# A change to a kernel

A Trainium2 kernel in raw Bass for eight cores. Each change is traced through the code before it is run; then its result is given, and at the end why.

## The inputs

From the reference program:

~~~python
D_MODEL = 2048
BATCH = 4
SEQ = 4096
DEPTH = 1
HEAD_DIM = 128
N_Q_HEADS = 8
N_KV_HEADS = 2
GQA_GROUP = N_Q_HEADS // N_KV_HEADS
ATTN_WIDTH = N_Q_HEADS * HEAD_DIM
KV_WIDTH = N_KV_HEADS * HEAD_DIM
CONV_WIDTH = D_MODEL - ATTN_WIDTH
CONV_GROUPS = 8
MIX_WIDTH = ATTN_WIDTH + CONV_WIDTH
CONV_K = 3
GRID_W = 64
Q_BLOCK = 128
ROPE_THETA = 10000.0
ROPE_AXIS_DIM = HEAD_DIM // 2
EPS = 1e-6
SPLIT_SIZES = (ATTN_WIDTH, KV_WIDTH, KV_WIDTH, ATTN_WIDTH,
               CONV_WIDTH, CONV_WIDTH, CONV_WIDTH, CONV_WIDTH)
IN_PROJ_WIDTH = sum(SPLIT_SIZES)
kernel_name = "hymba_gqa_axialrope_shortconv_block"
def setup_inputs(seed: int = 0) -> dict:
    key = jax.random.key(seed)
    ks = jax.random.split(key, 10)
    f32 = jnp.float32
    x = jax.random.normal(ks[0], (BATCH, SEQ, D_MODEL), f32)
    norm_in = 1.0 + 0.02 * jax.random.normal(ks[1], (DEPTH, D_MODEL), f32)
    w_in = jax.random.normal(ks[2], (DEPTH, D_MODEL, IN_PROJ_WIDTH), f32) * D_MODEL ** -0.5
    q_norm = 1.0 + 0.02 * jax.random.normal(ks[3], (DEPTH, HEAD_DIM), f32)
    k_norm = 1.0 + 0.02 * jax.random.normal(ks[4], (DEPTH, HEAD_DIM), f32)
    conv_w = jax.random.normal(ks[5], (DEPTH, CONV_K, CONV_WIDTH), f32) * CONV_K ** -0.5
    conv_b = 0.02 * jax.random.normal(ks[6], (DEPTH, CONV_WIDTH), f32)
    w_out = jax.random.normal(ks[7], (DEPTH, MIX_WIDTH, D_MODEL), f32) * MIX_WIDTH ** -0.5
    norm_final = 1.0 + 0.02 * jax.random.normal(ks[8], (D_MODEL,), f32)
    return {"x": x, "norm_in": norm_in, "w_in": w_in, "q_norm": q_norm, "k_norm": k_norm,
            "conv_w": conv_w, "conv_b": conv_b, "w_out": w_out, "norm_final": norm_final}
~~~

## The kernel

This version passes the check below. Parts that the changes do not touch are left out, as marked.

~~~python
import contextlib
import numpy as np
import concourse.bass as bass
import concourse.mybir as mybir
from concourse.bass_utils import run_bass_kernel_spmd
F32 = mybir.dt.float32
BF16 = mybir.dt.bfloat16
AF = mybir.ActivationFunctionType
ALU = mybir.AluOpType
AX = mybir.AxisListType
D = 2048
S = 4096
# ... lines 13 to 15 left out
KC = 16
OWN = 2048
NOT = OWN // 128
NKT = S // 128
NFR = NKT + 1
HALO = 0
NPAIR = NKT // 2
NQB = 4
# ... lines 24 to 26 left out
EPS = 1e-6
OFF_Q, OFF_K, OFF_V, OFF_GA, OFF_CB, OFF_CC, OFF_CX, OFF_GC = 0, 1024, 1280, 1536, 2560, 3584, 4608, 5632
SQ128 = float(np.sqrt(128.0))
# ... lines 30 to 37 left out
CONV += [(30, 0), (30, 1), (30, 2), (31, 0), (31, 1), (31, 2), (30, 3), (31, 3)]
CONV_AT = {slot: n for n, slot in enumerate(CONV)}
NCONV = len(CONV)
S1_COUNT = {4: 1, 5: 1, 17: 2, 18: 2, 19: 2}
# ... lines 42 to 47 stand in the diff
    return wi % 4 if wi < 8 else wi % 2
def w_load_no(wi):
    return wi // 4 + 1 if wi < 8 else 3 + (wi - 8) // 2
def w_prev(wi):
# ... lines 52 to 81 left out
    return len([1 for wi, b in CONV[:n] if wi % 4 == kind])
def build_program():
    nc = bass.Bass("TRN2", target_bir_lowering=False)
    def din(name, shape, dt=F32):
# ... lines 86 to 91 stand in the diff
    wga_d = din("wga", [NQH, 128, 2048])
# ... lines 93 to 98 stand in the diff
    convb_d = din("convb", [128, 8])
    gfin_d = din("gfin", [128, D])
    tabk_d = din("tabk", [NPAIR, 128, 2, 2, 64])
    tabq_d = din("tabq", [NQB, 128, 4, 2, 64])
    ident_d = din("ident", [128, 128])
    y = nc.dram_tensor("y", [OWN, D], F32, kind="ExternalOutput").ap()
    def sb(name, shape, dt=F32):
        return nc.alloc_sbuf_tensor(name, list(shape), dt)
    KT = sb("KT", [128, 2, S], BF16)
    V1 = sb("V1", [128, 2, NKT, 130], BF16)
    HN = sb("HN", [128, NQB, KC, 512], BF16)
    HH = sb("HH", [128, KC, 2], BF16)
    MIX = sb("MIX", [128, KC, OWN], BF16)
    PG = sb("PG", [128, 4, 1024], BF16)
    GT = sb("GT", [128, 2, 512], F32)
    OGQ = sb("OGQ", [128, 2, 512], BF16)
    QT0 = sb("QT0", [128, 512], BF16)
    WQA = sb("WQA", [128, 2, 2048], BF16)
    WR = sb("WR", [128, 2, 2048], BF16)
    U = sb("U", [128, OWN + 2], F32)
    QN = sb("QN", [128, 512], F32)
    RA = sb("RA", [128, 2, 256], F32)
    QB = sb("QB", [128, 4, 128], BF16)
# ... lines 122 to 124 left out
    IDENT = sb("IDENT", [128, 128], BF16)
    SMALL = sb("SMALL", [128, 62], F32)
    PS = nc.alloc_psum_tensor("PS", [128, 8, 512], F32)
    RSC, RS4 = SMALL[:, 0:4], SMALL[:, 4:12]
    RL = SMALL[:, 12:20]
# ... lines 130 to 134 left out
    XS01 = flat_f32(MIX[:, 0:4, :])
    XS = [XS01[:, 0:2048], XS01[:, 2048:4096], flat_f32(WQA[:, :, :])]
    XH = flat_f32(PG[:, :, :])
    HNB = [MIX[:, 4, :], MIX[:, 5, :]]
# ... lines 139 to 146 stand in the diff
    GK = QT0[:, 0:256].bitcast(F32)
    PT = [PG[:, i, :].rearrange("p (a b) -> p a b", a=2) for i in range(3)]
    GATE = [GT[:, 0, :], PG[:, 3, :].bitcast(F32)]
    TC = GT[:, 1, :]
    WQ = WQA[:, 0, :].rearrange("p (k c) -> p k c", k=KC)
    WGA = WQA[:, 1, :].rearrange("p (k c) -> p k c", k=KC)
    WCF = [WR[:, 0, :], WR[:, 1, :], MIX[:, 6, :], MIX[:, 7, :]]
    WC = [w.rearrange("p (k c) -> p k c", k=KC) for w in WCF]
    V0 = V1[:, 0, :, :].rearrange("p a b -> p (a b)")
    WOUT = [KT[:, 0, 0:D], KT[:, 0, D:2 * D], V0[:, 0:D], V0[:, D:2 * D]]
    for r in range(3):
        hn_blk = HN[:, r, :, :].rearrange("p a b -> p (a b)")
        WOUT += [hn_blk[:, i * D:(i + 1) * D] for i in range(4)]
    GFIN = U[:, 0:2048]
    XO = [flat_f32(WR[:, :, :]), flat_f32(WQA[:, :, :]), flat_f32(PG[:, :, :])]
    OSJ = GT[:, :, :].rearrange("p a b -> p (a b)").bitcast(BF16)
    def x_src(f):
        if f == HALO:
            return x_halo[:, :], 2
        if f <= NOT:
# ... lines 167 to 188 stand in the diff
        def sem(name):
            return es.enter_context(nc.semaphore(name))
        d_x = [sem("d_x%d" % i) for i in range(3)]
        d_xh = sem("d_xh")
        d_gb = sem("d_gb")
# ... lines 194 to 199 stand in the diff
        d_wq = sem("d_wq")
        d_wga = sem("d_wga")
        d_wo = [sem("d_wo%d" % i) for i in range(4)]
        d_gfin = sem("d_gfin")
        d_xo = [sem("d_xo%d" % i) for i in range(3)]
        d_y = [sem("d_y%d" % i) for i in range(3)]
        s_tr = sem("pe_front_tr")
        s_kv = sem("pe_kv")
# ... lines 208 to 218 left out
        a_sq = sem("act_front_sq")
        a_ht = sem("act_hn")
        a_ssq = sem("act_qk_sq")
        a_v = sem("act_v")
        a_kt = sem("act_kt")
        a_cc = sem("act_cc")
        a_tg = sem("act_tanh_c")
        a_uh = sem("act_halo")
        a_tga = sem("act_tanh_a")
        a_ex = sem("act_exp")
# ... lines 229 to 234 stand in the diff
        v_qn = sem("dve_qk_norm")
        v_qb = sem("dve_qk_rope")
        v_qt = sem("dve_qt")
# ... lines 238 to 250 left out
        p_pow = sem("pool_front_pow")
# ... lines 252 to 254 left out
        def wait_conv_read(eng, n):
            wi, b = CONV[n]
            j, kind = divmod(wi, 4)
            eng.wait_ge(conv_read[kind], 4 * j + b + 1)
        def wait_halo_read(eng, wi):
            eng.wait_ge(a_uh if wi % 4 == CC else v_halo, wi // 4 + 1)
        def wait_conv_done(eng, n):
            wi, b = CONV[n]
            j, kind = divmod(wi, 4)
            eng.wait_ge(s_conv[kind], 4 * j + b + 1)
        block = es.enter_context(nc.Block())
        @block.sync
# ... lines 267 to 276 stand in the diff
                sp.dma_start(out=TABK[p % 2], in_=tabk_d[p]).then_inc(d_tabk[p % 2], 16)
            def load_tabq(k):
                qb = k % NQB
                if k > 0:
                    sp.wait_ge(v_qb, NPAIR + k)
                sp.dma_start(out=TAB[:, :, :, :], in_=tabq_d[qb]).then_inc(d_tabq, 16)
            def load_xo(t):
                if t >= 3:
                    sp.wait_ge(d_y[t % 3], 16 * (t // 3))
                sp.dma_start(out=XO[t % 3], in_=x_own[t * 128:(t + 1) * 128, :]).then_inc(d_xo[t % 3], 16)
            load_x(0)
            load_x(1)
            sp.dma_start(out=GB, in_=gin_d).then_inc(d_gb, 16)
            load_x(2)
# ... lines 291 to 306 stand in the diff
            sp.wait_ge(s_ga, NBLK)
            load_xo(1)
            sp.wait_ge(s_conv[GC], 32)
            load_xo(0)
            sp.wait_ge(v_mc, 32)
            sp.dma_start(out=GFIN, in_=gfin_d).then_inc(d_gfin, 16)
            sp.wait_ge(v_og, NBLK)
            load_xo(2)
            for t in range(NOT - 1):
                sp.wait_ge(v_yo, t + 1)
                sp.dma_start(out=y[t * 128:(t + 1) * 128, :], in_=XO[t % 3]).then_inc(d_y[t % 3], 16)
                if t + 3 < NOT:
                    load_xo(t + 3)
            t = NOT - 1
            for db in range(4):
                c = slice(db * 512, (db + 1) * 512)
                sp.wait_ge(v_yo, t + db + 1)
                sp.dma_start(out=y[t * 128:(t + 1) * 128, c], in_=XO[t % 3][:, c]).then_inc(d_y[t % 3], 16)
            for i in range(3):
                sp.wait_ge(d_y[i], 16 * (len(range(i, t, 3)) + (4 if i == t % 3 else 0)))
        @block.tensor
        def _(pe):
            def front_transposes(f):
                n = rows(f)
                pe.wait_ge(v_hn, f + 1)
                if f > 0:
                    pe.wait_ge(a_ht, f)
                    pe.wait_ge(v_ht, f)
                for kc in range(KC):
                    psb = PS[:, 4 + kc // 8, :].bitcast(BF16)
                    ins = pe.transpose(out=psb[:, (kc % 8) * 128:(kc % 8) * 128 + n],
                                       in_=HNB[f % 2][0:n, kc * 128:(kc + 1) * 128], identity=IDENT[0:n, 0:n])
                ins.then_inc(s_tr, 1)
            def kv_project(f):
# ... lines 341 to 358 stand in the diff
            def k_transposes(p, bank):
                pe.wait_ge(v_qb, p + 1)
                psb = PS[:, bank, :].bitcast(BF16)
                for i in range(4):
                    ins = pe.transpose(out=psb[:, i * 128:(i + 1) * 128], in_=QB[:, i, :], identity=IDENT[:, :])
                ins.then_inc(s_kt, 1)
            def q_transposes(k, bank):
                pe.wait_ge(v_qb, NPAIR + k + 1)
                psb = PS[:, bank, :].bitcast(BF16)
                for i in range(4):
                    ins = pe.transpose(out=psb[:, i * 128:(i + 1) * 128], in_=QB[:, i, :], identity=IDENT[:, :])
                ins.then_inc(s_qt, 1)
            def o_transposes(k, bank):
                pe.wait_ge(v_og, k + 1)
                psb = PS[:, bank, :].bitcast(BF16)
                for i in range(4):
                    ins = pe.transpose(out=psb[:, i * 128:(i + 1) * 128], in_=OG[:, i, :], identity=IDENT[:, :])
                ins.then_inc(s_ot, 1)
            def token_major(w, k, bank, half):
                tt, kh = divmod(half, 2)
                for kc in range(kh * 8, kh * 8 + 8):
                    ins = pe.matmul(out=PS[:, bank, tt * 128:(tt + 1) * 128],
                                    lhsT=HN[:, k % NQB, kc, tt * 128:(tt + 1) * 128], rhs=w[:, kc, :],
                                    start=(kc == 0), stop=(kc == KC - 1))
                return ins
            def q_project(k, bank, half):
                if half == 0:
                    pe.wait_ge(d_wq, 16 * (k // NQB + 1))
                ins = token_major(WQ, k, bank, half)
                if half == 7:
                    ins.then_inc(s_q, 1)
            def gate_project(k, bank, half):
                if half == 0:
                    pe.wait_ge(d_wga, 16 * (k // NQB + 1))
                ins = token_major(WGA, k, bank, half)
                if half == 7:
                    ins.then_inc(s_ga, 1)
            def conv_project(n, kcs):
# ... lines 397 to 400 left out
                for kc in kcs:
                    ins = pe.matmul(out=PS[:, conv_bank(n), :], lhsT=WC[w_home(wi)][:, kc, :], rhs=HN[:, b, kc, :],
                                    start=(kc == 0), stop=(kc == KC - 1))
                if kcs[-1] == KC - 1:
                    ins.then_inc(s_conv[kind], 1)
            def conv_halo(wi, bank, col):
                for kc in range(KC):
                    ins = pe.matmul(out=PS[:, bank, col:col + 2], lhsT=WC[w_home(wi)][:, kc, :],
                                    rhs=HH[:, kc, :], start=(kc == 0), stop=(kc == KC - 1))
                ins.then_inc(s_hcc if wi % 4 == CC else s_hcx, 1)
            def scores(e):
# ... lines 412 to 417 left out
                for i in range(2):
                    kt = 2 * s + i
                    ins = pe.matmul(out=PS[:, 2 * (e % 2) + i, :], lhsT=KT[:, h // 4, kt * 128:(kt + 1) * 128],
                                    rhs=QT[k % 2], start=True, stop=True)
                ins.then_inc(s_qk, 1)
            def values(e):
# ... lines 424 to 428 left out
                for i in range(2):
                    kt = 2 * s + i
                    for qt in range(4):
                        ins = pe.matmul(out=PS[:, 4 + qt // 2, (qt % 2) * 256:(qt % 2) * 256 + 129],
                                        lhsT=PT[e % 3][:, i, qt * 128:(qt + 1) * 128], rhs=V1[:, h // 4, kt, 0:129],
                                        start=(kt == 0 and qt % 2 == 0), stop=(kt == NKT - 1), skip_group_check=True)
                ins.then_inc(s_pv, 1)
            def fill(k, seg, half):
# ... lines 437 to 447 left out
                elif seg == 0:
# ... lines 449 to 456 left out
                elif seg == 1:
# ... lines 458 to 463 left out
                elif seg == 2:
                    if half == 0:
                        pe.wait_ge(v_qn, NPAIR + k + 2)
                    gate_project(k + 1, bank, half)
                elif seg == 3:
# ... lines 469 to 474 left out
                elif seg == 4:
# ... lines 476 to 484 left out
                        if k in HALO_IN:
                            wait_halo_read(pe, HALO_IN[k])
                    conv_project(n0 + 3, range(2 * half, 2 * half + 2))
# ... lines 488 to 506 stand in the diff
                for n in s1_slots(f):
# ... lines 508 to 513 stand in the diff
            k_transposes(NPAIR - 2, 5)
            wait_conv_read(pe, N1 - 4)
            conv_project(N1 - 2, range(KC))
            pe.wait_ge(v_qn, NPAIR - 1)
            pe.wait_ge(a_v, NPAIR - 1)
            for half in range(8):
                gate_project(0, 1, half)
            pe.wait_ge(a_kt, NPAIR - 1)
            k_transposes(NPAIR - 1, 5)
            wait_conv_read(pe, N1 - 3)
            conv_project(N1 - 1, range(KC))
            pe.wait_ge(v_qn, NPAIR + 1)
# ... lines 526 to 528 left out
            for k in range(NBLK):
                for s in range(NST):
                    e = k * NST + s
                    if e == 0:
                        pe.wait_ge(v_qn, NPAIR)
                        pe.wait_ge(a_v, NPAIR)
# ... lines 535 to 539 left out
            for t in range(NOT):
                if t == 0:
                    pe.wait_ge(a_ex, NSTEP)
                elif t == 1:
# ... lines 544 to 548 left out
                for db in range(4):
                    for ec in range(KC):
                        if t == 0 and db == 0 and ec % 4 == 0:
                            pe.wait_ge(d_wo[ec // 4], 64)
                        ins = pe.matmul(out=PS[:, 4 * (t % 2) + db, :], lhsT=MIX[:, ec, t * 128:(t + 1) * 128],
                                        rhs=WOUT[ec][:, db * 512:(db + 1) * 512],
                                        start=(ec == 0), stop=(ec == KC - 1))
                    if t == NOT - 1 and db < 3:
                        ins.then_inc(s_op, 1)
# ... lines 558 to 561 left out
                ins.then_inc(s_op, 1)
        @block.scalar
        def _(act):
            def front_square(f):
                n = rows(f)
# ... lines 567 to 576 stand in the diff
                src = PS[:, 4, :].bitcast(BF16).rearrange("p (a b) -> p a b", a=8)[:, :, 0:n]
                act.copy(out=hn_dst(f, 0), in_=src).then_inc(a_ht, 1)
            def row_squares(n, src):
                for i in range(4):
# ... lines 581 to 586 left out
                    act.activation(out=JNK[:, c % 2, :], in_=src(i), func=AF.Square,
                                   accum_out=RS4[:, col:col + 1]).then_inc(a_ssq, 1)
            def k_squares(p):
                b = kv_banks(p)
                act.wait_ge(s_kv, 2 * p + 2)
                row_squares(p, lambda i: PS[:, b + i % 2, (i // 2) * 128:(i // 2 + 1) * 128])
            def q_squares(k, bank):
                act.wait_ge(s_q, k + 1)
                row_squares(NPAIR + k, lambda i: PS[:, bank, i * 128:(i + 1) * 128])
# ... lines 596 to 603 stand in the diff
                act.copy(out=KT[:, :, p * 256:(p + 1) * 256], in_=src).then_inc(a_kt, 1)
            def conv_evict(n):
                wi, b = CONV[n]
                j, kind = divmod(wi, 4)
                bank = conv_bank(n)
                if kind == CC:
# ... lines 610 to 612 left out
                    act.copy(out=U[:, 1 + b * 512:1 + (b + 1) * 512], in_=PS[:, bank, :]).then_inc(a_cc, 1)
                elif kind == GC:
# ... lines 615 to 618 left out
                    act.activation(out=TC, in_=PS[:, bank, :], func=AF.Tanh, scale=0.5).then_inc(a_tg, 1)
            def halo_evict(j, bank):
# ... lines 621 to 625 left out
                act.copy(out=UHC, in_=PS[:, bank, 0:2]).then_inc(a_uh, 1)
            def gate_tanh(k, bank):
# ... lines 628 to 630 left out
                act.activation(out=GATE[k % 2], in_=PS[:, bank, :], func=AF.Tanh, scale=0.5).then_inc(a_tga, 1)
            for f in range(3):
                front_square(f)
            front_copy(0)
            for f in range(NFR):
                if f - 1 in S1_HALO:
# ... lines 637 to 649 stand in the diff
            k_squares(NPAIR - 1)
            conv_evict(N1 - 3)
            q_squares(0, 4)
            kt_copy(NPAIR - 2, 5)
            conv_evict(N1 - 2)
            gate_tanh(0, 1)
            kt_copy(NPAIR - 1, 5)
            conv_evict(N1 - 1)
            act.wait_ge(v_const, 1)
            for k in range(NBLK):
                n0 = SLOT0[k]
                for s in range(NST):
# ... lines 662 to 665 left out
                    act.activation(out=PT[e % 3], in_=PS[:, 2 * (e % 2):2 * (e % 2) + 2, :], func=AF.Exp,
                                   bias=NEGB, scale=1.0).then_inc(a_ex, 1)
# ... lines 668 to 681 left out
            for t in range(NOT - 1):
# ... lines 683 to 687 left out
                act.activation(out=OSJ, in_=XO[t % 3], func=AF.Square,
                               accum_out=RSC[:, t % 4:t % 4 + 1]).then_inc(a_osq, 1)
            act.wait_ge(a_osq, NOT - 1)
            for db in range(4):
                act.wait_ge(v_oa, NOT + db)
                act.activation(out=OSJ[:, db * 512:(db + 1) * 512], in_=XO[(NOT - 1) % 3][:, db * 512:(db + 1) * 512],
                               func=AF.Square, accum_out=RL[:, db:db + 1]).then_inc(a_osq, 1)
        @block.vector
        def _(dve):
            chain = [0]
            def ch(ins):
                ins.then_inc(v_ch, 1)
                chain[0] += 1
            def ch_wait():
                dve.wait_ge(v_ch, chain[0])
# ... lines 703 to 708 stand in the diff
                n = rows(f)
                dve.wait_ge(p_pow, f + 1)
                if f >= 2:
                    dve.wait_ge(s_tr, f - 1)
                if f == 0:
                    dve.wait_ge(d_gb, 16)
                dve.scalar_tensor_tensor(out=HNB[f % 2][0:n, :], in0=x_buf(f)[0:n, :],
                                         scalar=RSC[0:n, f % 4:f % 4 + 1], in1=GB[0:n, :],
                                         op0=ALU.mult, op1=ALU.mult).then_inc(v_hn, 1)
            def front_copy(f):
                n = rows(f)
# ... lines 720 to 728 stand in the diff
                dve.wait_ge(p_qpow, n + 1)
                for i in range(4):
                    c = (n % 2) * 4 + i
                    ins = dve.scalar_tensor_tensor(out=QN[:, i * 128:(i + 1) * 128], in0=src(i),
                                                   scalar=RS4[:, c:c + 1], in1=gain, op0=ALU.mult, op1=ALU.mult)
                ins.then_inc(v_qn, 1)
            def rope(n, x1, x2, ct, st, ta, tb, o1, o2):
                dve.wait_ge(v_qn, n + 1)
                dve.tensor_tensor(out=ta, in0=x2, in1=st, op=ALU.mult)
                dve.tensor_tensor(out=tb, in0=x1, in1=st, op=ALU.mult)
                ch(dve.tensor_tensor(out=x1, in0=x1, in1=ct, op=ALU.mult))
                ch(dve.tensor_tensor(out=x2, in0=x2, in1=ct, op=ALU.mult))
                dve.wait_ge(v_ch, chain[0] - 1)
                dve.tensor_tensor(out=o1, in0=x1, in1=ta, op=ALU.subtract)
                ch_wait()
                dve.tensor_tensor(out=o2, in0=x2, in1=tb, op=ALU.add).then_inc(v_qb, 1)
            def k_post(p):
                b = kv_banks(p)
                qk_norm(p, lambda i: PS[:, b + i % 2, (i // 2) * 128:(i // 2 + 1) * 128], GK)
# ... lines 748 to 751 left out
                T = TABK[p % 2]
                ct = T[:, :, 0, :].unsqueeze(1).to_broadcast([128, 2, 2, 64])
                st = T[:, :, 1, :].unsqueeze(1).to_broadcast([128, 2, 2, 64])
# ... lines 755 to 758 left out
            def q_post(k, bank):
                n = NPAIR + k
                qk_norm(n, lambda i: PS[:, bank, i * 128:(i + 1) * 128], GQ[:, :])
                dve.wait_ge(d_tabq, 16 * (k + 1))
                if k == 0:
                    dve.wait_ge(s_kt, NPAIR)
# ... lines 765 to 772 left out
            def qt_copy(k, bank):
                dve.wait_ge(s_qt, k + 1)
                dve.tensor_copy(out=QT[k % 2], in_=PS[:, bank, :].bitcast(BF16)[:, 0:512]).then_inc(v_qt, 1)
            def gate(k, bank):
                dve.wait_ge(a_tga, k + 1)
                dve.scalar_tensor_tensor(out=GATE[k % 2], in0=GATE[k % 2], scalar=1.0, in1=PS[:, bank, :],
                                         op0=ALU.add, op1=ALU.mult).then_inc(v_gate, 1)
            def normalise(k):
# ... lines 781 to 784 left out
                ch_wait()
# ... lines 786 to 788 left out
                for qt in range(4):
                    o = PS[:, 4 + qt // 2, (qt % 2) * 256:(qt % 2) * 256 + 128]
                    ins = dve.scalar_tensor_tensor(out=OG[:, qt, :], in0=o, scalar=RL[:, c + qt:c + qt + 1],
                                                   in1=GATE[k % 2][:, qt * 128:(qt + 1) * 128],
                                                   op0=ALU.mult, op1=ALU.mult)
                ins.then_inc(v_og, 1)
            def ot_copy(k, bank):
                h, qb = divmod(k, NQB)
                dve.wait_ge(s_ot, k + 1)
                dve.tensor_copy(out=MIX[:, h, qb * 512:(qb + 1) * 512],
                                in_=PS[:, bank, :].bitcast(BF16)[:, 0:512]).then_inc(v_ma, 1)
            taps_at = {}
            def conv_taps(n):
# ... lines 802 to 812 left out
                ch_wait()
                ch(dve.scalar_tensor_tensor(out=TC, in0=U[:, u0 - 1:u0 + 511], scalar=CONVW[:, 3 * j:3 * j + 1],
                                            in1=TC, op0=ALU.mult, op1=ALU.add))
                ch_wait()
                ch(dve.scalar_tensor_tensor(out=TC, in0=U[:, u0 + 1:u0 + 513],
                                            scalar=CONVW[:, 3 * j + 2:3 * j + 3], in1=TC,
                                            op0=ALU.mult, op1=ALU.add))
                taps_at[n] = chain[0]
            def conv_evict(n, taps_done=False):
# ... lines 822 to 827 left out
                if kind == CX:
                    dve.wait_ge(a_cc, c + 1)
                    dve.wait_ge(s_conv[CX], c + 1)
                    dve.tensor_tensor(out=U[:, u0:u0 + 512], in0=PS[:, bank, :], in1=U[:, u0:u0 + 512],
                                      op=ALU.mult).then_inc(v_cx, 1)
                elif kind == CB:
# ... lines 834 to 837 left out
                    dve.tensor_tensor(out=U[:, u0 - 1:u0 + 511], in0=PS[:, bank, :], in1=TC,
                                      op=ALU.mult).then_inc(v_cb, 1)
                elif kind == GC:
                    dve.wait_ge(a_tg, c + 1)
                    dve.scalar_tensor_tensor(out=TC, in0=TC, scalar=1.0, in1=PS[:, bank, :],
                                             op0=ALU.add, op1=ALU.mult).then_inc(v_sg, 1)
                    dve.wait_ge(v_sg, c + 1)
                    dve.wait_ge(v_cb, c + 1)
                    dve.scalar_tensor_tensor(out=MIX[:, 8 + j, b * 512:(b + 1) * 512], in0=zb, scalar=0.5, in1=TC,
                                             op0=ALU.mult, op1=ALU.mult).then_inc(v_mc, 1)
            def halo_evict(j, bank, col):
                dve.wait_ge(a_uh, j + 1)
                dve.wait_ge(s_hcx, j + 1)
                dve.tensor_tensor(out=U[:, 0:1], in0=PS[:, bank, col:col + 1], in1=UHC[:, 0:1], op=ALU.mult)
                dve.tensor_tensor(out=U[:, OWN + 1:OWN + 2], in0=PS[:, bank, col + 1:col + 2], in1=UHC[:, 1:2],
                                  op=ALU.mult).then_inc(v_halo, 1)
            front_ms(0)
            front_ms(1)
            front_scale(0)
# ... lines 857 to 872 stand in the diff
                    ch(dve.reduce_max(out=SM[:, 1:2], in_=GK, axis=AX.X, apply_absolute_value=True))
                    ch_wait()
                    ch(dve.tensor_tensor(out=SM[:, 2:3], in0=SM[:, 0:1], in1=SM[:, 1:2], op=ALU.mult))
                    ch_wait()
                    ch(dve.tensor_scalar(out=NEGB, in0=SM[:, 2:3], scalar1=-SQ128, scalar2=None, op0=ALU.mult))
                    ch_wait()
                    dve.tensor_scalar(out=GQ[:, :], in0=GQ[:, :], scalar1=1.0 / SQ128, scalar2=None,
                                      op0=ALU.mult).then_inc(v_const, 1)
# ... lines 881 to 885 left out
            qk_ms(NPAIR - 1)
            conv_evict(N1 - 3)
            k_post(NPAIR - 1)
            qk_ms(NPAIR)
# ... lines 890 to 894 left out
            for k in range(NBLK):
# ... lines 896 to 903 left out
                if k + 1 < NBLK:
                    qk_ms(NPAIR + k + 1)
# ... lines 906 to 921 left out
            for t in range(NOT - 1):
# ... lines 923 to 926 left out
                dve.tensor_tensor(out=xo, in0=PS[:, 4 * (t % 2):4 * (t % 2) + 4, :].rearrange("p a b -> p (a b)"),
                                  in1=xo, op=ALU.add).then_inc(v_oa, 1)
                dve.wait_ge(a_osq, t + 1)
                dve.tensor_scalar(out=RSC[:, c:c + 1], in0=RSC[:, c:c + 1], scalar1=1.0 / D, scalar2=EPS,
                                  op0=ALU.mult, op1=ALU.add).then_inc(v_oms, 1)
                dve.wait_ge(p_opow, t + 1)
                dve.wait_ge(v_oa, t + 1)
                dve.scalar_tensor_tensor(out=xo, in0=xo, scalar=RSC[:, c:c + 1], in1=GFIN,
                                         op0=ALU.mult, op1=ALU.mult).then_inc(v_yo, 1)
            t = NOT - 1
            xo = XO[t % 3]
            dve.wait_ge(d_xo[t % 3], 16 * (t // 3 + 1))
            for db in range(4):
                dve.wait_ge(s_op, t + db + 1)
                dve.tensor_tensor(out=xo[:, db * 512:(db + 1) * 512], in0=PS[:, 4 * (t % 2) + db, :],
                                  in1=xo[:, db * 512:(db + 1) * 512], op=ALU.add).then_inc(v_oa, 1)
                if db == 1:
                    dve.wait_ge(a_osq, t + 1)
                    ch(dve.tensor_scalar(out=RL[:, 4:5], in0=RL[:, 0:1], scalar1=EPS * D, scalar2=None, op0=ALU.add))
                if db >= 2:
                    dve.wait_ge(a_osq, t + db)
                    ch_wait()
                    ch(dve.tensor_tensor(out=RL[:, 3 + db:4 + db], in0=RL[:, 2 + db:3 + db], in1=RL[:, db - 1:db],
                                         op=ALU.add))
            dve.wait_ge(a_osq, t + 4)
            ch_wait()
            dve.tensor_scalar(out=RL[:, 7:8], in0=RL[:, 3:4], scalar1=RL[:, 6:7], scalar2=1.0 / D,
                              op0=ALU.add, op1=ALU.mult).then_inc(v_oms, 1)
            dve.wait_ge(p_opow, t + 1)
            dve.wait_ge(v_oa, t + 4)
            for db in range(4):
                c = slice(db * 512, (db + 1) * 512)
                dve.scalar_tensor_tensor(out=xo[:, c], in0=xo[:, c], scalar=RL[:, 7:8], in1=GFIN[:, c],
                                         op0=ALU.mult, op1=ALU.mult).then_inc(v_yo, 1)
        @block.gpsimd
        def _(pool):
# ... lines 963 to 974 stand in the diff
                    wait_conv_done(pool, CONV_AT[(wo, 3)])
                    if wo % 4 == CC:
                        pool.wait_ge(s_hcc, wo // 4 + 1)
# ... lines 978 to 981 left out
            for c in range(4):
                pool.dma_start(out=WKV[:, 4 * c:4 * c + 4, :].rearrange("p k c -> p (k c)"),
                               in_=wkv_d[c]).then_inc(d_wkv[c], 16)
            pool.memset(V1[:, :, :, 128:130], 2.0)
            pool.memset(MHALF, -0.5).then_inc(p_init, 1)
            pool.wait_ge(p_init, 1)
# ... lines 988 to 995 stand in the diff
                    load_conv(0)
                    load_conv(1)
                if f == 5:
# ... lines 999 to 1004 stand in the diff
                    load_conv(5)
                if f == 20:
                    load_conv(6)
                if f == 21:
                    load_conv(7)
                if f == 25:
                    load_conv(8)
# ... lines 1012 to 1018 stand in the diff
            qk_pow(NPAIR)
            for k in range(NBLK):
                if k + 1 < NBLK:
                    qk_pow(NPAIR + k + 1)
# ... lines 1023 to 1035 left out
                for r in {NBLK - 3: (0,), NBLK - 2: (1, 2)}.get(k, ()):
# ... lines 1037 to 1040 left out
            for t in range(NOT):
                pool.wait_ge(v_oms, t + 1)
                r = RSC[:, t % 4:t % 4 + 1] if t < NOT - 1 else RL[:, 7:8]
                pool.tensor_tensor(out=r, in0=r, in1=MHALF[:, 0:1], op=ALU.pow).then_inc(p_opow, 1)
    return nc
def _rope_tables():
    grid_w = 64
    nrows = S // grid_w
    row = np.repeat(np.arange(nrows, dtype=np.float32), grid_w)
    col = np.tile(np.arange(grid_w, dtype=np.float32), nrows)
    inv_freq = (np.float32(10000.0) ** (-(np.arange(0, 64, 2, dtype=np.float32)) / np.float32(64.0))).astype(np.float32)
    ang_r = (row[:, None] * inv_freq[None, :]).astype(np.float32)
    ang_c = (col[:, None] * inv_freq[None, :]).astype(np.float32)
    tab = np.zeros((S, 2, 64), dtype=np.float32)
    tab[:, 0, 0:32] = np.cos(ang_r)
    tab[:, 0, 32:64] = np.cos(ang_c)
    tab[:, 1, 0:32] = np.sin(ang_r)
    tab[:, 1, 32:64] = np.sin(ang_c)
    return tab
def _chunked(w):
    return w.reshape(KC, 128, w.shape[1]).transpose(1, 0, 2)
_NC_CACHE = {}
def kernel(x, norm_in, w_in, q_norm, k_norm, conv_w, conv_b, w_out, norm_final):
    x = np.asarray(x, dtype=np.float32)
    w = np.asarray(w_in, dtype=np.float32)[0]
    wo = np.ascontiguousarray(np.asarray(w_out, dtype=np.float32)[0].reshape(KC, 128, D))
    perm = np.concatenate([np.arange(0, 32), np.arange(64, 96), np.arange(32, 64), np.arange(96, 128)])
    gin = np.ascontiguousarray(np.broadcast_to(np.asarray(norm_in, dtype=np.float32)[0][None, :], (128, D)))
    gfin = np.ascontiguousarray(np.broadcast_to(np.asarray(norm_final, dtype=np.float32)[None, :], (128, D)))
    gq = np.asarray(q_norm, dtype=np.float32)[0][perm]
    gk = np.asarray(k_norm, dtype=np.float32)[0][perm]
    gq_rep = np.ascontiguousarray(np.broadcast_to(gq[None, :], (128, 128)))
    gk_rep = np.ascontiguousarray(np.broadcast_to(gk[None, :], (128, 128)))
    cw = np.asarray(conv_w, dtype=np.float32)[0]
    convw = np.ascontiguousarray(cw.reshape(3, 8, 128).transpose(2, 1, 0).reshape(128, 24))
# ... lines 1076 to 1081 stand in the diff
    wga = np.stack([_chunked(w[:, OFF_GA + h * 128:OFF_GA + (h + 1) * 128]).reshape(128, 2048)
                    for h in range(NQH)])
    wcv = np.stack([_chunked(w[:, off + j * 128:off + (j + 1) * 128]).reshape(128, 2048)
                    for j in range(8) for off in (OFF_CC, OFF_CX, OFF_CB, OFF_GC)])
    tab = _rope_tables()
    ident = np.eye(128, dtype=np.float32)
# ... lines 1088 to 1091 left out
    for c in range(NCORES):
        b, h = c // 2, c % 2
        own = slice(h * OWN, (h + 1) * OWN)
        oth = slice((1 - h) * OWN, (2 - h) * OWN)
        xh = np.zeros((2, D), dtype=np.float32)
        if h == 0:
            xh[1] = x[b, OWN]
        else:
# ... lines 1100 to 1105 stand in the diff
                                         .reshape(NPAIR, 2, 128, 2, 64).transpose(0, 2, 1, 3, 4)),
            "tabq": np.ascontiguousarray(tab[own].reshape(NQB, 4, 128, 2, 64).transpose(0, 2, 1, 3, 4)),
            "ident": ident,
        })
    res = run_bass_kernel_spmd(nc, in_maps, core_ids=list(range(NCORES)))
    out = np.empty((NB, S, D), dtype=np.float32)
    for c in range(NCORES):
        b, h = c // 2, c % 2
        out[b, h * OWN:(h + 1) * OWN] = np.asarray(res.results[c]["y"], dtype=np.float32)
    return out
~~~

## The check

Each version is built for the chip and then run in the instruction-level simulator with its race detector on. The run must end, and the outputs must be finite and agree with the reference within bounds. A version can fail by a data race, a semaphore race, a deadlock, NaN or inf, wrong values, a read of memory that it has not written, or a refusal by the build. The simulator fills memory that was never written with NaN and refuses most reads of bytes that still belong to an earlier tile. The race detector takes semaphore waits and drains, with what follows from them, as order. Queue order serves between TensorE's matmuls and transposes, except in the row-tile case below; on another engine it does not order a compute instruction's write after an earlier compute instruction's read, whatever the distance. It also counts as data races, when nothing orders them, two engines on one PSUM bank and 32-partition quadrant, reads included; two matmuls from different row tiles of one tiling mode into one bank and quadrant; and two Pool instructions in which different Q7 cores both read or both write the same 16 partitions, the cores being counted from each operand's start partition. A wait on an engine's compute instruction covers its earlier compute instructions. Most reads of SBUF or PSUM bytes last written under another tensor's name are refused, padding included.

## Change 1, to the kernel above

~~~diff
--- before.py
+++ after.py
@@ -42,6 +42,12 @@
 S1_COUNT.update({f: 1 for f in list(range(8, 17)) + list(range(20, NFR))})
 S1_FIRST = {f: sum(S1_COUNT.get(i, 0) for i in range(f)) for f in range(-1, NFR)}
 S1_HALO = {5: 0, 23: 1}
+XT_AT = {13: (0,), 14: (1,), 15: (2,), 16: (4, 5), 17: (3,)}
+SQ_AT = {17: (17,), 18: (18, 19)}
+SQ_AT.update({f: (f + 1,) for f in range(19, NFR - 1)})
+MS_AT = {18: (17,), 19: (18, 19)}
+MS_AT.update({f: (f,) for f in range(20, NFR)})
+XT_AT.update({t + 12: (t,) for t in range(6, NOT)})
 def s1_slots(f):
     return range(S1_FIRST[f], S1_FIRST[f] + S1_COUNT.get(f, 0))
 def w_home(wi):
@@ -86,6 +92,7 @@
         return nc.dram_tensor(name, list(shape), dt, kind="ExternalInput").ap()
     x_own = din("x_own", [OWN, D])
     x_oth = din("x_oth", [OWN, D])
+    x_otht = din("x_otht", [NOT, 128, 2048])
     x_halo = din("x_halo", [2, D])
     wkv_d = din("wkv", [4, 128, 2048])
     wq_d = din("wq", [NQH, 128, 2048])
@@ -93,6 +100,7 @@
     wcv_d = din("wcv", [32, 128, 2048])
     wout_d = din("wout", [KC, 128, D])
     gin_d = din("gin", [128, D])
+    gcol_d = din("gcol", [128, KC])
     gq_d = din("gq", [128, 128])
     gk_d = din("gk", [128, 128])
     convw_d = din("convw", [128, 24])
@@ -139,8 +147,11 @@
     SQJ = MIX[:, 9, :]
     GB = flat_f32(MIX[:, 10:12, :])
     WKV = MIX[:, 12:16, :].rearrange("p a b -> p (a b)").rearrange("p (k c) -> p k c", k=KC)
-    HNO = [PG[:, 2 * i:2 * i + 2, :].rearrange("p a b -> p (a b)").rearrange("p (k c) -> p k c", k=KC)
-           for i in range(2)]
+    XTF = [PG[:, 2 * i:2 * i + 2, :].rearrange("p a b -> p (a b)") for i in range(2)]
+    XTF += [MIX[:, i, :] for i in (5, 4, 10, 11)]
+    XT = [b.rearrange("p (k c) -> p k c", k=KC) for b in XTF]
+    NXT = len(XTF)
+    GCOL = GT[:, 0, 0:KC]
     QT = [QT0[:, :], OGQ[:, 1, :]]
     OG = OGQ[:, 0, :].rearrange("p (t d) -> p t d", t=4)
     TABK = [OGQ[:, i, :].bitcast(F32).rearrange("p (t c f) -> p t c f", t=2, c=2) for i in range(2)]
@@ -167,22 +178,24 @@
             return x_own[(f - 1) * 128:f * 128, :], 128
         t = f - 1 - NOT
         return x_oth[t * 128:(t + 1) * 128, :], 128
+    def ring(f):
+        return f - 1 if f <= NOT else f + 3
     def x_buf(f):
-        return XH if f == HALO else XS[(f - 1) % 3]
+        return XH if f == HALO else XS[ring(f) % 3]
     def wait_x(eng, f):
         if f == HALO:
             eng.wait_ge(d_xh, 16)
         else:
-            eng.wait_ge(d_x[(f - 1) % 3], 16 * ((f - 1) // 3 + 1))
+            eng.wait_ge(d_x[ring(f) % 3], 16 * (ring(f) // 3 + 1))
     def rows(f):
         return 2 if f == HALO else 128
     def hn_dst(f, k0):
         if f == HALO:
             return HH[:, k0:k0 + 8, :]
-        if f <= NOT:
-            o = f - 1
-            return HN[:, o // 4, k0:k0 + 8, (o % 4) * 128:(o % 4 + 1) * 128]
-        return HNO[f % 2][:, k0:k0 + 8, :]
+        o = f - 1
+        return HN[:, o // 4, k0:k0 + 8, (o % 4) * 128:(o % 4 + 1) * 128]
+    def sum_col(f):
+        return RSC[:, f % 4:f % 4 + 1] if f <= NOT else RL[:, f % 8:f % 8 + 1]
     def kv_banks(p):
         return 2 * (p % 2)
     with contextlib.ExitStack() as es:
@@ -194,6 +207,8 @@
         d_const = sem("d_const")
         d_id = sem("d_id")
         d_wkv = [sem("d_wkv%d" % i) for i in range(4)]
+        d_xt = [sem("d_xt%d" % i) for i in range(6)]
+        d_gcol = sem("d_gcol")
         d_tabk = [sem("d_tabk0"), sem("d_tabk1")]
         d_tabq = sem("d_tabq")
         d_wc = [sem("d_wc%d" % i) for i in range(4)]
@@ -229,6 +244,7 @@
         a_osq = sem("act_out_sq")
         v_const = sem("dve_const")
         v_ms = sem("dve_front_ms")
+        v_wg = sem("dve_wkv_gain")
         v_hn = sem("dve_hnb")
         v_ht = sem("dve_hn")
         v_qms = sem("dve_qk_ms")
@@ -267,10 +283,21 @@
         def _(sp):
             def load_x(f):
                 src, n = x_src(f)
-                if f >= 4:
+                if f > NOT + 3:
+                    sp.wait_ge(a_sq, f - 2)
+                elif f > NOT:
+                    sp.wait_ge(v_wg, f - NOT + 1)
+                elif f >= 4:
                     sp.wait_ge(v_hn, f - 2)
-                done = d_xh if f == HALO else d_x[(f - 1) % 3]
+                done = d_xh if f == HALO else d_x[ring(f) % 3]
                 sp.dma_start(out=x_buf(f)[0:n, :], in_=src).then_inc(done, 16)
+            def load_wkv_f32(c):
+                i = NOT + c
+                if c < 3:
+                    sp.wait_ge(v_hn, i - 1)
+                else:
+                    sp.wait_ge(v_wg, 1)
+                sp.dma_start(out=XS[i % 3], in_=wkv_d[c]).then_inc(d_x[i % 3], 16)
             def load_tabk(p):
                 if p >= 2:
                     sp.wait_ge(v_qb, p - 1)
@@ -291,16 +318,21 @@
             load_x(3)
             for dst, src in ((GQ[:, :], gq_d), (GK, gk_d), (CONVW, convw_d), (CONVB, convb_d)):
                 sp.dma_start(out=dst, in_=src).then_inc(d_const, 16)
+            sp.dma_start(out=GCOL, in_=gcol_d).then_inc(d_gcol, 16)
             for f in range(4, NFR):
+                if f == NOT + 1:
+                    for c in range(3):
+                        load_wkv_f32(c)
+                    load_tabk(6)
+                    load_tabk(7)
+                    load_wkv_f32(3)
                 load_x(f)
                 if f == 4:
                     load_tabk(0)
                 if f == 6:
                     load_tabk(1)
-                if f >= 10 and f % 2 == 0:
-                    load_tabk((f - 6) // 2)
-            load_tabk(NPAIR - 2)
-            load_tabk(NPAIR - 1)
+                if f % 2 == 0 and f >= 10:
+                    load_tabk((f - 6) // 2 if f <= NOT else (f - 2) // 2)
             load_tabq(0)
             for k in range(1, NBLK):
                 load_tabq(k)
@@ -341,18 +373,23 @@
                 t = f - 1
                 p = t // 2
                 bank = kv_banks(p) + t % 2
-                pe.wait_ge(a_ht, f + 1)
-                pe.wait_ge(v_ht, f + 1)
+                if t < NOT:
+                    pe.wait_ge(a_ht, f + 1)
+                    pe.wait_ge(v_ht, f + 1)
+                else:
+                    pe.wait_ge(d_xt[(t - NOT) % NXT], 16 * ((t - NOT) // NXT + 1))
                 if t % 2 == 0 and p >= 2:
                     pe.wait_ge(v_qn, p - 1)
                     pe.wait_ge(a_v, p - 1)
                 for kc in range(KC):
                     if t == 0 and kc % 4 == 0:
                         pe.wait_ge(d_wkv[kc // 4], 16)
+                    if t == NOT and kc % 4 == 0:
+                        pe.wait_ge(v_wg, kc // 4 + 1)
                     if t < NOT:
                         lhsT = HN[:, t // 4, kc, (t % 4) * 128:(t % 4 + 1) * 128]
                     else:
-                        lhsT = HNO[f % 2][:, kc, :]
+                        lhsT = XT[(t - NOT) % NXT][:, kc, :]
                     ins = pe.matmul(out=PS[:, bank, :], lhsT=lhsT, rhs=WKV[:, kc, :],
                                     start=(kc == 0), stop=(kc == KC - 1))
                 ins.then_inc(s_kv, 1)
@@ -488,19 +525,21 @@
             pe.wait_ge(d_id, 16)
             front_transposes(0)
             for f in range(NFR):
-                if f + 1 < NFR:
+                if f < NOT:
                     if f - 1 in S1_HALO:
                         pe.wait_ge(v_halo, S1_HALO[f - 1] + 1)
                     if f >= 6 and f % 2 == 0:
                         pe.wait_ge(a_kt, (f - 6) // 2 + 1)
                     front_transposes(f + 1)
-                if f > 0:
+                if f > 0 and f != NOT + 1:
                     kv_project(f)
                 if f >= 5 and f % 2 == 1:
-                    pe.wait_ge(v_ht, min(f + 2, NFR))
+                    pe.wait_ge(v_ht, min(f + 2, NOT + 1))
+                    if f > NOT:
+                        pe.wait_ge(a_kt, (f - 5) // 2)
                     k_transposes((f - 5) // 2, 5)
                 if f in S1_HALO:
-                    pe.wait_ge(a_ht, f + 2)
+                    pe.wait_ge(a_ht, min(f + 2, NOT + 1))
                     for wi, col in ((4 * S1_HALO[f] + CC, 0), (4 * S1_HALO[f] + CX, 2)):
                         pe.wait_ge(d_wc[w_home(wi)], 16 * w_load_no(wi))
                         conv_halo(wi, 4, col)
@@ -508,6 +547,8 @@
                     if n >= 2:
                         wait_conv_read(pe, n - 2)
                     conv_project(n, range(KC))
+                if f == NOT + 1:
+                    kv_project(f)
             for half in range(8):
                 q_project(0, 4, half)
             pe.wait_ge(a_kt, NPAIR - 2)
@@ -567,10 +608,12 @@
                 wait_x(act, f)
                 if f > 0:
                     act.wait_ge(a_sq, f)
-                if f >= 4:
+                if f >= NOT + 9:
+                    act.wait_ge(a_v, (f - 9) // 2 + 1)
+                elif 4 <= f <= NOT:
                     act.wait_ge(v_hn, f - 3)
                 act.activation(out=SQJ[0:n, :], in_=x_buf(f)[0:n, :], func=AF.Square,
-                               accum_out=RSC[0:n, f % 4:f % 4 + 1]).then_inc(a_sq, 1)
+                               accum_out=sum_col(f)[0:n, :]).then_inc(a_sq, 1)
             def front_copy(f):
                 n = rows(f)
                 act.wait_ge(s_tr, f + 1)
@@ -596,8 +639,16 @@
             def v_copy(p):
                 b = kv_banks(p)
                 act.wait_ge(s_kv, 2 * p + 2)
-                src = PS[:, b:b + 2, 256:512].rearrange("p t (h d) -> p h t d", h=2)
-                act.copy(out=V1[:, :, 2 * p:2 * p + 2, 0:128], in_=src).then_inc(a_v, 1)
+                if 2 * p < NOT:
+                    src = PS[:, b:b + 2, 256:512].rearrange("p t (h d) -> p h t d", h=2)
+                    act.copy(out=V1[:, :, 2 * p:2 * p + 2, 0:128], in_=src).then_inc(a_v, 1)
+                else:
+                    act.wait_ge(p_pow, 2 * p + 3)
+                    for i in range(2):
+                        src = PS[:, b + i, 256:512].rearrange("p (h d) -> p h d", h=2)
+                        ins = act.activation(out=V1[:, :, 2 * p + i, 0:128], in_=src, func=AF.Copy,
+                                             scale=sum_col(2 * p + 1 + i))
+                    ins.then_inc(a_v, 1)
             def kt_copy(p, bank):
                 act.wait_ge(s_kt, p + 1)
                 src = PS[:, bank, :].bitcast(BF16)[:, 0:512].rearrange("p (h c) -> p h c", h=2)
@@ -637,13 +688,15 @@
                     halo_evict(S1_HALO[f - 1], 4)
                 for n in s1_slots(f - 1):
                     conv_evict(n)
-                if f + 1 < NFR:
+                if f < NOT:
                     front_copy(f + 1)
                 if f >= 3 and f % 2 == 1:
                     v_copy((f - 3) // 2)
                     k_squares((f - 3) // 2)
-                if f + 3 < NFR:
+                if f + 3 <= NOT:
                     front_square(f + 3)
+                for i in SQ_AT.get(f, ()):
+                    front_square(i)
                 if f >= 5 and f % 2 == 1:
                     kt_copy((f - 5) // 2, 5)
             v_copy(NPAIR - 1)
@@ -703,6 +756,14 @@
             def front_ms(f):
                 n = rows(f)
                 dve.wait_ge(a_sq, f + 1)
+                if f > NOT:
+                    c = (f - 1) % 4
+                    ch(dve.tensor_scalar(out=RSC[:, c:c + 1], in0=sum_col(f), scalar1=EPS / D, scalar2=EPS * EPS,
+                                         op0=ALU.mult, op1=ALU.add))
+                    ch_wait()
+                    dve.tensor_scalar(out=sum_col(f), in0=sum_col(f), scalar1=1.0 / D, scalar2=EPS,
+                                      op0=ALU.mult, op1=ALU.add).then_inc(v_ms, 1)
+                    return
                 dve.tensor_scalar(out=RSC[0:n, f % 4:f % 4 + 1], in0=RSC[0:n, f % 4:f % 4 + 1], scalar1=1.0 / D,
                                   scalar2=EPS, op0=ALU.mult, op1=ALU.add).then_inc(v_ms, 1)
             def front_scale(f):
@@ -720,9 +781,25 @@
                 dve.wait_ge(s_tr, f + 1)
                 src = PS[:, 5, :].bitcast(BF16).rearrange("p (a b) -> p a b", a=8)[:, :, 0:n]
                 dve.tensor_copy(out=hn_dst(f, 8), in_=src).then_inc(v_ht, 1)
+            def wkv_gain(c):
+                i = NOT + c
+                if c == 0:
+                    dve.wait_ge(d_gcol, 16)
+                    dve.wait_ge(s_kv, NOT)
+                dve.wait_ge(d_x[i % 3], 16 * (i // 3 + 1))
+                dve.tensor_tensor(out=WKV[:, 4 * c:4 * c + 4, :],
+                                  in0=XS[i % 3].rearrange("p (k c) -> p k c", k=4),
+                                  in1=GCOL[:, 4 * c:4 * c + 4].unsqueeze(2).to_broadcast([128, 4, 512]),
+                                  op=ALU.mult).then_inc(v_wg, 1)
             def qk_ms(n):
                 dve.wait_ge(a_ssq, 4 * n + 4)
                 c = (n % 2) * 4
+                if NOT // 2 <= n < NPAIR:
+                    m = RS4[:, c:c + 4].rearrange("p (h t) -> p h t", h=2)
+                    q = RSC[:, 2 * (n % 2):2 * (n % 2) + 2].unsqueeze(1).to_broadcast([128, 2, 2])
+                    dve.scalar_tensor_tensor(out=m, in0=m, scalar=1.0 / 128, in1=q,
+                                             op0=ALU.mult, op1=ALU.add).then_inc(v_qms, 1)
+                    return
                 dve.tensor_scalar(out=RS4[:, c:c + 4], in0=RS4[:, c:c + 4], scalar1=1.0 / 128, scalar2=EPS,
                                   op0=ALU.mult, op1=ALU.add).then_inc(v_qms, 1)
             def qk_norm(n, src, gain):
@@ -857,16 +934,21 @@
             front_scale(1)
             front_copy(0)
             for f in range(NFR):
-                if f + 2 < NFR:
+                if f + 2 <= NOT:
                     front_ms(f + 2)
+                for i in MS_AT.get(f, ()):
+                    front_ms(i)
                 if f - 1 in S1_HALO:
                     halo_evict(S1_HALO[f - 1], 4, 2)
                 for n in s1_slots(f - 1):
                     conv_evict(n)
-                if f + 1 < NFR:
+                if f < NOT:
                     front_copy(f + 1)
-                if f + 2 < NFR:
+                if f + 2 <= NOT:
                     front_scale(f + 2)
+                if f == NOT + 1:
+                    for c in range(4):
+                        wkv_gain(c)
                 if f == 2:
                     dve.wait_ge(d_const, 64)
                     ch(dve.reduce_max(out=SM[:, 0:1], in_=GQ[:, :], axis=AX.X, apply_absolute_value=True))
@@ -963,12 +1045,22 @@
             def front_pow(f):
                 n = rows(f)
                 pool.wait_ge(v_ms, f + 1)
-                r = RSC[0:n, f % 4:f % 4 + 1]
+                r = sum_col(f)[0:n, :]
                 pool.tensor_tensor(out=r, in0=r, in1=MHALF[0:n, 0:1], op=ALU.pow).then_inc(p_pow, 1)
             def qk_pow(n):
                 pool.wait_ge(v_qms, n + 1)
                 r = RS4[:, (n % 2) * 4:(n % 2) * 4 + 4]
                 pool.tensor_tensor(out=r, in0=r, in1=MHALF, op=ALU.pow).then_inc(p_qpow, 1)
+            def load_xt(t):
+                if t < 2:
+                    pool.wait_ge(v_hn, 1)
+                elif t < 4:
+                    pool.wait_ge(s_tr, NOT - 2 + t)
+                elif t < NXT:
+                    pool.wait_ge(v_hn, NOT + 1)
+                else:
+                    pool.wait_ge(s_kv, NOT + t - NXT + 1)
+                pool.dma_start(out=XTF[t % NXT], in_=x_otht[t]).then_inc(d_xt[t % NXT], 16)
             def load_conv(wi):
                 if wi >= 4:
                     wo = w_prev(wi)
@@ -988,8 +1080,10 @@
             for f in range(2):
                 front_pow(f)
             for f in range(NFR):
-                if f + 2 < NFR:
+                if f + 2 <= NOT:
                     front_pow(f + 2)
+                for i in MS_AT.get(f, ()):
+                    front_pow(i)
                 if f >= 3 and f % 2 == 1:
                     qk_pow((f - 3) // 2)
                 if f == 2:
@@ -999,6 +1093,8 @@
                     load_conv(2)
                 if f == 6:
                     load_conv(3)
+                for t in XT_AT.get(f, ()):
+                    load_xt(t)
                 if f == 17:
                     load_conv(4)
                 if f == 19:
@@ -1012,7 +1108,7 @@
                 if f == 28:
                     load_conv(9)
                 if f == 31:
-                    pool.wait_ge(v_hn, NFR)
+                    pool.wait_ge(a_sq, NFR)
                     pool.dma_start(out=WQA[:, 0, :], in_=wq_d[0]).then_inc(d_wq, 16)
                     pool.dma_start(out=WQA[:, 1, :], in_=wga_d[0]).then_inc(d_wga, 16)
             qk_pow(NPAIR - 1)
@@ -1076,6 +1172,7 @@
     convb = np.ascontiguousarray(np.asarray(conv_b, dtype=np.float32)[0].reshape(8, 128).T)
     kv = np.concatenate([w[:, OFF_K:OFF_K + 128][:, perm], w[:, OFF_K + 128:OFF_K + 256][:, perm],
                          w[:, OFF_V:OFF_V + 256]], axis=1)
+    gcol = np.ascontiguousarray(np.asarray(norm_in, dtype=np.float32)[0].reshape(KC, 128).T)
     wkv = np.ascontiguousarray(_chunked(kv).reshape(128, 4, 2048).transpose(1, 0, 2))
     wq = np.stack([_chunked(w[:, OFF_Q + h * 128:OFF_Q + (h + 1) * 128][:, perm]).reshape(128, 2048)
                    for h in range(NQH)])
@@ -1100,6 +1197,9 @@
             xh[0] = x[b, OWN - 1]
         in_maps.append({
             "x_own": np.ascontiguousarray(x[b, own]), "x_oth": np.ascontiguousarray(x[b, oth]), "x_halo": xh,
+            "x_otht": np.ascontiguousarray(x[b, oth].reshape(NOT, 128, KC, 128).transpose(0, 3, 2, 1)
+                                           .reshape(NOT, 128, 2048)),
+            "gcol": gcol,
             "wkv": wkv, "wq": wq, "wga": wga, "wcv": wcv, "wout": wo, "gin": gin, "gq": gq_rep, "gk": gk_rep,
             "convw": convw, "convb": convb, "gfin": gfin,
             "tabk": np.ascontiguousarray(np.concatenate([tab[own], tab[oth]], axis=0)
~~~

### Trace

1. Hunks in order.
   - Tables `XT_AT`, `SQ_AT`, `MS_AT`. Inputs `x_otht`, `gcol`.
   - `HNO` gives way to six `XT` buffers: two PG halves, then MIX 5, 4, 10, 11. `GCOL` lies in GT row 0.
   - `ring(f)` shifts other-half tiles by four d_x slots. `sum_col` uses RL for f > 16.
   - SP: `load_wkv_f32`, new tabk order. PE: no transposes past f = 16, kv from XT.
   - ACT: V scaled in `v_copy`, squares moved. DVE: two-part `front_ms`, `wkv_gain`, new `qk_ms`. Pool: `load_xt`, moved pows. Host: `gcol`, `x_otht`.

2. Arithmetic. Other-half K is now projected from raw x with gain folded into WKV, so K_raw = K/r. The true norm is K_raw / sqrt(mean(K_raw²) + EPS/r²), and EPS/r² = EPS·sum/D + EPS². `scalar1=EPS / D, scalar2=EPS * EPS` is that. V needs r: `scale=sum_col(2 * p + 1 + i)` after the pow. RS4 index i is h*2+t, because `row_squares` uses bank `b + i % 2` and head `i // 2`; `"p (h t) -> p h t"` with q broadcast over h fits. RSC column (f-1)%4 equals t%4, and `2 * (n % 2)` picks it.

3. Layout. `reshape(NOT,128,KC,128).transpose(0,3,2,1)` gives [t, d, kc, token], which is what `lhsT = XT[...][:, kc, :]` wants. The f32 to bf16 cast is a DMA from Pool, the queue on which the Trainium skill's DMA page allows a cast. `gcol` is [128, 16], and GCOL's broadcast to [128, 4, 512] matches the WKV chunk.

4. Ring of XS. wkv chunks take i = 16..19 and f = 17..32 take 20..35. Chunk 0 (slot 1) follows ring 13, f = 14, needing v_hn 15 = `i - 1`; chunk 2 needs 17. Chunk 3 follows chunk 0 and waits v_wg 1. f = 17 follows chunk 1: v_wg 2. f = 19: v_wg 4. f = 20 follows f = 17: a_sq 18 = f-2. f = 32 follows 29: a_sq 30. Each load on one d_x waits for the previous consumer, so the counts do not mix.

5. Could SP cycle? tabk 2..5 go at f = 10..16; 6 and 7 at f = 17; 8..15 at 18..32. All are present. tabk(7) waits v_qb 6, older than anything at f = 17. Then chunk 3 needs `wkv_gain(0)`, which needs s_kv 16 from PE's f = 16 and chunk 0. x(17) comes after v_wg 2, so ACT's f = 17 square is met before DVE's `front_ms(17)` at f = 18. PE at f = 17 does K transposes and convs before `kv_project(17)`; the convs need evictions that DVE and ACT place before their gain and V work. No cycle there.

6. XT loads. t = 0,1: XH is last read by `front_scale(0)`, v_hn 1. t = 2 is HNB[1], last transposed at f = 15: s_tr 16 = NOT-2+2. t = 3 is HNB[0], f = 16: s_tr 17. t = 4,5 are GB: v_hn 17. t = 6: s_kv 17, the projection of other tile 0. t = 15: s_kv 26, of tile 9, same buffer 3. Waits on d_xt: t = 6 needs 32, and the second load is that one. Pool at f = 18 blocks on `kv_project(17)` after issuing `front_pow(17)`; that projection needs XT 0, v_wg, v_qn 7 and a_v 7, none from later Pool work.

7. `v_copy(8)` at ACT f = 19 waits p_pow 19, `front_pow(18)`, at Pool f = 19 before `qk_pow(8)`. Its squares 18 and 19 ran at ACT f = 18. `qk_pow(8)` then waits k_squares(8), behind that same v_copy: in order. Middle trip, f = 25: v_copy(11) needs p_pow 25, Pool's f = 24. Last: v_copy(15) needs p_pow 33, Pool's f = 32, after the WQ loads, which wait a_sq 33; square(32) is at ACT f = 31 behind v_copy(14), needing p_pow 31, Pool f = 30. It ends.

8. Is RL reuse ordered? Square 25 overwrites column 1, read by v_copy(8): a_v (16)//2+1 = 9. Square 32 overwrites that of 24: a_v 12, v_copy(11) reads 23 and 24. DVE and Pool uses precede via p_pow.

9. RSC write after read on DVE, where queue order does not count. `front_ms(21)` rewrites the column that `qk_ms(8)` read. `k_post(8)` waits p_qpow 9, which follows v_qms 9. Its loop line is unseen, but PE's f = 21 K transpose needs it and it sits by f = 20. For `front_ms(17)` against `front_scale(16)`: SP waited v_hn 17 before x(17), and a_sq 18 carries that. In-place sums follow `ch_wait()`, which also covers the later RSC read.

10. WKV: `wkv_gain(0)` waits s_kv 16, the last read of the ungained weights; PE waits v_wg 1..4 per four chunks. GCOL: next written by `gate_tanh(0, 1)`, after gate_project, which PE issues after v_wg 4.

11. PE waits that left with the transposes. Bank 5: `pe.wait_ge(a_kt, (f - 5) // 2)` at f = 17 wants 6, kt_copy(5). f = 15 has its a_kt 5 from f = 14. Bank 4: the f = 23 halo uses `min(f + 2, NOT + 1)` = 17; q_project later overwrites it, and v_qb 14 at f = 31 covers DVE's halo read at f = 24, which itself waited a_uh.

12. SQJ is MIX 9, which GC evictions of j = 1 also write. Squares now run until ACT f = 31; DVE's a_sq 33 wait is `front_ms(32)` at f = 32. Any (7, b) eviction before that would race. Slots by f: 16 at f = 19 (second), then one each from 20, so slot 28 is at PE f = 31 and evicted at DVE f = 32, after front_ms(32). The CONV head is left out. load_conv(8) at f = 25 and load_conv(9) at f = 28, each after its predecessor's fourth block, fit an order by weight with (7, 0) = 28, as does the appended tail starting at 30. Not proven, but fitting.

13. Operands: ACT Copy with a [128,1] fp32 scale from PSUM to SBUF is an ACTIVATE with a pointer scale. DVE's two SBUF inputs all start at partition 0. V1 reads PSUM only after s_kv 2p+2, and DVE's K read follows the squares, so no bank is shared without order.

14. Weighing: no printed line leaves an access open. The riskiest new access is SQJ's late write against the j = 1 GC output, closed by `front_ms(32)`'s `dve.wait_ge(a_sq, f + 1)` if the unseen slot order is as inferred. The forecast is a pass, with a race there as the main alternative.

Verdict before the run: it passes the check (chance of passing: 77 in 100).

### Result

The version passed the check. It also gave the right result on a Trainium2 chip.

## Why change 1 passed

A near version deadlocked:

~~~text
DeadlockException: Deadlock detected!
simulate(): machine quiescent with 5 timeline(s) still parked — deadlock:
  Core 0: ACT waits for SP, SP waits for DVE, DVE waits for ACT.
  Core 0: ACT is stuck at I-15973 (EventSemaphore, just before kernel.py:610): d_x2 (Sem102) is 96 and must be >= 112. SP I-101 (DMACopy, kernel.py:289) would add 16, but comes 3 instructions after I-98, where SP is stuck; 5 more instructions would add to it.
[cut]
~~~

From that version to this one:

~~~diff
--- before.py
+++ after.py
@@ -44,4 +44,8 @@
 S1_HALO = {5: 0, 23: 1}
 XT_AT = {13: (0,), 14: (1,), 15: (2,), 16: (4, 5), 17: (3,)}
+SQ_AT = {17: (17,), 18: (18, 19)}
+SQ_AT.update({f: (f + 1,) for f in range(19, NFR - 1)})
+MS_AT = {18: (17,), 19: (18, 19)}
+MS_AT.update({f: (f,) for f in range(20, NFR)})
 XT_AT.update({t + 12: (t,) for t in range(6, NOT)})
 def s1_slots(f):
@@ -318,6 +322,9 @@
             for f in range(4, NFR):
                 if f == NOT + 1:
-                    for c in range(4):
+                    for c in range(3):
                         load_wkv_f32(c)
+                    load_tabk(6)
+                    load_tabk(7)
+                    load_wkv_f32(3)
                 load_x(f)
                 if f == 4:
@@ -325,8 +332,6 @@
                 if f == 6:
                     load_tabk(1)
-                if f >= 10 and f % 2 == 0:
-                    load_tabk((f - 6) // 2)
-            load_tabk(NPAIR - 2)
-            load_tabk(NPAIR - 1)
+                if f % 2 == 0 and f >= 10:
+                    load_tabk((f - 6) // 2 if f <= NOT else (f - 2) // 2)
             load_tabq(0)
             for k in range(1, NBLK):
@@ -689,6 +694,8 @@
                     v_copy((f - 3) // 2)
                     k_squares((f - 3) // 2)
-                if f + 3 < NFR:
+                if f + 3 <= NOT:
                     front_square(f + 3)
+                for i in SQ_AT.get(f, ()):
+                    front_square(i)
                 if f >= 5 and f % 2 == 1:
                     kt_copy((f - 5) // 2, 5)
@@ -930,6 +937,6 @@
                 if f + 2 <= NOT:
                     front_ms(f + 2)
-                if NOT < f + 1 < NFR:
-                    front_ms(f + 1)
+                for i in MS_AT.get(f, ()):
+                    front_ms(i)
                 if f - 1 in S1_HALO:
                     halo_evict(S1_HALO[f - 1], 4, 2)
@@ -1076,6 +1083,6 @@
                 if f + 2 <= NOT:
                     front_pow(f + 2)
-                if NOT < f + 1 < NFR:
-                    front_pow(f + 1)
+                for i in MS_AT.get(f, ()):
+                    front_pow(i)
                 if f >= 3 and f % 2 == 1:
                     qk_pow((f - 3) // 2)
~~~

The riskiest place is the hand-over of XS from weight chunks to other-half tiles. `load_x(17)` waits `v_wg` 2. `wkv_gain(0)` stands at DVE trip 17 and waits `s_kv` 16. That needs PE's `kv_project(16)`, which waits `a_ht` 17, the `front_copy(16)` at ACT trip 15. So ACT must not ask for x(17) before that copy. `SQ_AT = {17: (17,), ...}` puts the square at ACT trip 17, and `MS_AT` puts `front_ms(17)` at DVE trip 18, after the gains.

The near version squared tile 17 at ACT trip 14 (`f + 3 < NFR`). Ring 20 is the seventh load on d_x2, so its wait is 112; 96 means chunk 1 had landed. I-101 is the load of x(17), the next one on d_x2. Before it stand its own wait on `v_wg` 2, chunk 3's load and chunk 3's wait, so SP's I-98, three before I-101, is chunk 3's wait on `v_wg` 1. The gain cannot run, because its `s_kv` 16 needs `front_copy(16)`, which ACT still owes. Which DVE wait was parked is not printed. The message says that DVE waits for ACT, so it was one that ACT raises and not the wait on `s_kv`, which PE raises. `front_ms(17)` at DVE trip 16 would also have closed a cycle, since it stood before the gain (not run alone). The repair also moves `load_tabk(6)` and `load_tabk(7)` ahead of chunk 3: in the near version they stood at SP trips 18 and 20, behind the same wait on `v_wg` 1. If `k_post(6)`, whose place is left out, comes before the gain on DVE, that order closed one more cycle (not run alone either). The rule comes from the code's program order and the message: each engine stops at its first unmet wait.

The trace in hindsight. The forecast was right. Step 5 decided it, but only in part: it placed x(17) behind `v_wg` 2 and put square and mean after that, without counting that ACT must pass `front_copy(16)` before it asks for x(17). Step 14 ranked SQJ as riskiest instead. Step 5 also lists tables 6 and 7 at f = 17 without saying that they must come before SP's wait on `v_wg` 1 if DVE needs them ahead of the gain. Step 7's "Its squares 18 and 19", read of `v_copy(8)`, is a slip: that copy scales by the sums of tiles 17 and 18, squared at ACT trips 17 and 18. The order that the step finds still holds. Steps 9 ("sits by f = 20") and 12 ("Not proven, but fitting") rest on left-out lines. The passing run, race detector on, settles both doubts for the simulator; the chip run shows only right values.

To carry over. When a buffer ring gains loads that wait on another engine's later work, list for each engine which trip first waits on the new load, and check that everything the releasing instruction needs comes in an earlier trip of that engine.
